# A change to a kernel

A Trainium2 kernel in raw Bass. Each change is traced through the code before it is run; then its result is given, and at the end why.

## The inputs

From the reference program:

~~~python
D_MODEL = 1024
BATCH = 1
SEQ = 512
DEPTH = 2
N_MIXERS = 2
N_MLA_LAYERS = (DEPTH + 1) // 2
N_DIFF_LAYERS = DEPTH // 2
MLA_NOPE = 128
MLA_ROPE = 64
MLA_V = 128
MLA_HEADS = D_MODEL // MLA_V
MLA_Q_LORA = 384
MLA_KV_LORA = 256
MLA_ROPE_THETA = 10000.0
DIFF_HEAD_DIM = 64
DIFF_HEADS = D_MODEL // (2 * DIFF_HEAD_DIM)
DIFF_ROT_DIM = DIFF_HEAD_DIM // 4
ROPE_THETA = 500000.0
D_FF = 4 * D_MODEL
Q_BLOCK = 128
DEEPNORM_ALPHA = (2 * DEPTH) ** 0.25
DEEPNORM_BETA = (8 * DEPTH) ** -0.25
LN_EPS = 1e-5
RMS_EPS = 1e-6
CHUNK = 64
FOX_HEADS = 8
FOX_HEAD_DIM = D_MODEL // FOX_HEADS
RET_HEADS = 4
RET_QK_DIM = D_MODEL // RET_HEADS
RET_V_DIM = 2 * D_MODEL // RET_HEADS
D_FF_2 = -(-8 * D_MODEL // (3 * 256)) * 256
ROPE_BASE = 10000.0
EPS = 1e-6
N_FOX_LAYERS = (DEPTH + 1) // 2
N_RET_LAYERS = DEPTH // 2
_drawn_inputs = setup_inputs
def setup_inputs(seed=0):
    out = dict(first_inputs(seed))
    for name, value in second_inputs(seed + 1).items():
        if name != "x":
            out[name + "_2"] = value
    return out
def setup_inputs(seed=0):
    import zlib
    import numpy as np
    out = dict(_drawn_inputs(seed))
    spreads = {}
    factors = {'mla_q_norm': 8.0,
     'mla_kv_norm': 8.0,
     'diff_lambda_q2': 8.0,
     'diff_subln': 5.651,
     'final_norm_2': 23.687,
     'norm_ffn_2': 2.692,
     'norm_mix_2': 2.89}
    for name, (base, spread) in spreads.items():
        noise = np.random.default_rng([zlib.crc32(name.encode()), seed]).standard_normal(out[name].shape)
        drawn = base * np.exp(spread * noise) if base else spread * noise
        out[name] = __import__('jax').numpy.asarray(drawn.astype(out[name].dtype))
    for name, factor in factors.items():
        out[name] = (out[name] * factor).astype(out[name].dtype)
    return out
~~~

## The kernel

This version passes the check below. Parts that the changes do not touch are left out, as marked.

~~~python
import math
from contextlib import ExitStack
import concourse.bass as bass
import numpy as np
from concourse import mybir
F32 = mybir.dt.float32
F32R = mybir.dt.float32r
I32 = mybir.dt.int32
ACT = mybir.ActivationFunctionType
ALU = mybir.AluOpType
AX = mybir.AxisListType.X
P = 128
T = 512
TT = T // P
# ... lines 15 to 27 left out
MLA_SCALE = (NOPE + ROPE) ** -0.5
DIFF_SCALE = 64 ** -0.5
FOX_SCALE = 128 ** -0.5
RET_SCALE = RDK ** -0.5
# ... lines 32 to 45 left out
TURN_AT = {0: (0, 0), 1: (1, 0), 3: (1, 384), 2: (2, 0)}
TURNED = {kb: 512 * b + c for kb, (b, c) in TURN_AT.items()}
PACKED = {q: P * (q * (q + 1) // 2) for q in range(TT)}
def score_tiles(t):
    tiles = []
    for bank, places in DIFF_SCORES if t == "diff" else PLAIN_SCORES:
# ... lines 52 to 67 left out
TAIL_BANK = (4, 5, 6, 7, 0, 1, 2, 3)
# ... lines 69 to 89 left out
DRAIN_BANK = {
# ... lines 91 to 101 left out
    bank = DRAIN_BANK[t][which][n]
    earlier = [y for y in DRAIN[t][:DRAIN[t].index((which, n))] if DRAIN_BANK[t][y[0]][y[1]] == bank]
# ... lines 104 to 123 left out
def value_bank(t, p, half):
    if t == "mla":
        return ((2, 3), (6, 4), (6, 5), (6, 5))[p][half]
    return (7, 5)[half] if p == 0 else (5, 6)[half]
# ... lines 128 to 175 left out
        last = PAIRS - 1
# ... lines 177 to 223 left out
INDEX = {name: n for n, (name, _) in enumerate(UNITS)}
BLOCK = {b: n + 1 for n, b in enumerate(BLOCKS)}
# ... lines 226 to 229 left out
for _n, (_name, _dmas) in enumerate(UNITS):
# ... lines 231 to 233 left out
ONCE_PER_HEAD = {"q_in": HEADS, "k_in": HEADS, "o_hi": HEADS, "o_lo": HEADS, "row_rec": TT * HEADS, "values": HEADS,
                 "turned": 3 * HEADS, "turned_in": 3 * HEADS, "probs": TT * HEADS, "v_in": TT * PAIRS}
# ... lines 236 to 246 left out
COUNTED = {f"{stage}_{event}": (f"{kind}_{event}", total * n)
           for kind, stages, events in SHARED for n, stage in enumerate(stages) for event, total in events.items()}
for _n, _stage in enumerate(("mla", "diff", "fox")):
# ... lines 250 to 259 left out
def after(names, by=1):
# ... lines 261 to 264 left out
def memory(nc, ctx, dram):
# ... lines 266 to 274 left out
    def upto(name, n):
        return sem(name), n + COUNTED.get(name, (name, 0))[1]
    m.sem, m.upto = sem, upto
    m.bank = [ctx.enter_context(nc.psum_tensor(f"bank{n}", [P, 512], F32)) for n in range(8)]
    m.w_raw, m.w_hi, m.w_lo = sb("w_raw", [P, 2, SLOT]), sb("w_hi", [P, 2, SLOT], F32R), sb("w_lo", [P, 2, SLOT], F32R)
    m.x = sb("x_residual", [P, TT, D])
    m.h_hi, m.h_lo = sb("h_hi", [P, KC, T], F32R), sb("h_lo", [P, KC, T], F32R)
    m.act_hi, m.act_lo = sb("act_hi", [P, 7, T], F32R), sb("act_lo", [P, 7, T], F32R)
    tok = sb("tokbuf", [P, KC * T])
# ... lines 284 to 286 left out
    m.decay_rows = tok[:, 0:RH * T]
    m.decay = m.decay_rows.rearrange("p (h t) -> p h t", h=RH)
    m.ret_angles = tok[:, 3 * D:4 * D]
    m.ret_cos, m.ret_sin = tok[:, 3 * D:3 * D + T], tok[:, 3 * D + T:4 * D]
    m.r_hi, m.r_lo = sb("split_hi", [P, 2048], F32R), sb("split_lo", [P, 2048], F32R)
    work = sb("work", [P, 8192])
    def view(at, n, a=None):
# ... lines 294 to 298 left out
    m.probs, m.probs2, m.turned = view(4096, 1280), view(5376, 1280), view(6656, 1280)
    m.tmp = view(3072, 1024, 2)
    m.rot_tmp = [tok[:, 512 * n:512 * n + 512] for n in range(2)]
    m.k_pe_tmp = [m.turned[:, 512 * n:512 * n + 512] for n in range(2)]
    m.diff_tmp = [tok[:, 512 * n:512 * n + 512] for n in range(4)]
# ... lines 304 to 309 stand in the diff
    m.silu, m.prod = view(0, 1024, 2), view(1024, 1024, 2)
    m.squares, m.centered = view(4096, D), view(4096 + D, 2 * D, 2)
    m.rb_q = tok[:, 1536:2048]
    m.pos, m.ang, m.turns = view(6656, 512), view(7168, 512), view(7680, 512)
    m.rb = sb("rstd_rows", [P, T])
    m.rope_cos, m.rope_sin = sb("rope_cos", [P, T]), sb("rope_sin", [P, T])
    m.ret_tmp = [tok[:, 2 * D:2 * D + T], tok[:, 2 * D + T:3 * D], m.rope_cos[:, :], m.rope_sin[:, :]]
    m.consts = sb("consts", [P, 6 * P + 4])
    m.ident, m.rope_cols, m.mask, m.tri = (m.consts[:, at:at + n] for at, n in ((0, P), (P, 4), (P + 4, T), (5 * P + 4, P)))
    m.ones = sb("ones", [P, P])
    m.cols = sb("cols", [P, NROWS])
# ... lines 321 to 329 left out
    m.wf_two, m.c_hi = m.r_hi[:, 0:128].rearrange("p (k n) -> p k n", k=KC), m.r_hi[:, 128:160].rearrange("p (t n) -> p t n", t=TT)
# ... lines 331 to 338 left out
def col(m, name, n):
    at = ROWS[name][0] + n
    return m.cols[:, at:at + 1]
def weight(m, names, width, kc):
    s = slot(names)
    return tuple(w[:, s, 0:width].rearrange("p (k n) -> p k n", k=kc) for w in (m.w_hi, m.w_lo))
def sp_program(m, sp):
    d, s = m.dram, m.sem
    def raw(names, at, width, kc=None):
        v = m.w_raw[:, slot(names), at:at + width]
        return v.rearrange("p (k n) -> p k n", k=kc) if kc else v
    def load(names, parts, i=None):
        if INDEX[names[0]] >= 2:
            sp.wait_ge(*m.upto("w_lo_ready", along(i, [QUARTERS * (INDEX[n] - 1) for n in names])))
        for dst, src in parts:
            sp.dma_start(dst, src).then_inc(s(f"w_landed{slot(names)}"), 16)
    def cols(w, first, n):
# ... lines 356 to 358 left out
    def wide(names, w, firsts, i=None):
        load(names, [(raw(names, 0, 2048, KC), cols(w, along(i, firsts) if i is not None else firsts[0], 256))], i)
    def tall(names, w, firsts, i=None):
        load(names, [(raw(names, 0, 2048, 2), rows(w, along(i, firsts) if i is not None else firsts[0], 2))], i)
    def x_tiles(*tiles):
        for t in tiles:
# ... lines 365 to 368 left out
    for part in range(QUARTERS):
        sp.dma_start(kv[:, 2 * part:2 * part + 2, :], cols(d["mla_w_dkv"][0], 0, 256)[:, 2 * part:2 * part + 2, :]).then_inc(s(f"kv{part}_in"), 16)
    x_tiles(2, 3)
    pe_cols = m.w_raw[:, slot(["pe"]), 0:2048].rearrange("p (k n) -> p k n", k=KC)
    load(["pe"], [(pe_cols[:, :, 0:64], cols(d["mla_w_dkv"][0], KVL, ROPE)),
                  (pe_cols[:, :, 64:128], cols(d["mla_w_dkv"][0], KVL, ROPE)),
                  (pe_cols[:, :, 128:256], cols(d["mla_w_dq"][0], 0, P))])
    for name, (at, n) in ROWS.items():
# ... lines 377 to 379 left out
    sp.dma_start(m.pos.bitcast(I32), d["positions"].broadcast_to([P, T])).then_inc(s("pos_in"), 16)
# ... lines 381 to 387 left out
    def mla_pair(p):
        n = [f"mla.p{p}"]
        uq = raw(n, 0, 1152, 3)
        parts = [(uq[:, :, at:at + width], cols(d["mla_w_uq"][0], p * 2 * (NOPE + ROPE) + first, width)) for at, first, width in
                 [(0, 0, NOPE), (NOPE, NOPE + ROPE, NOPE)] +
                 [(2 * NOPE + ROPE * j, NOPE + (NOPE + ROPE) * j, ROPE) for j in range(2)]]
        load(n, parts + [(raw(n, 1152, 1024, 2), cols(d["mla_w_ukv"][0], p * 512, 512))])
    mla_pair(0)
    for n, x in enumerate(("q1", "k1", "q2", "k2")):
        sp.dma_start(m.lam_in[:, n, :], d[f"diff_lambda_{x}"].broadcast_to([P, 64])).then_inc(s("lam_in"), 16)
    sp.dma_start(m.wf[:, :, :], cols(d["fox_w_in_2"][0], 3 * D, 8)).then_inc(s("wf_in"), 16)
# ... lines 399 to 443 left out
    def beside_ffn0():
        sp.wait_ge(*m.upto("mla_rope_made", 2))
        sp.wait_ge(*m.upto("ln0_done", TT))
        sp.dma_start(m.pos.bitcast(I32), d["positions"].broadcast_to([P, T])).then_inc(s("pos_in"), 16)
# ... lines 448 to 483 left out
        at = (lambda first, width: along(i, [first + width * h for h in hs]) if i is not None else first + width * hs[0])
# ... lines 485 to 502 left out
    for name, part, first in (("v10", 1, 2 * D), ("g00", 0, 4 * D), ("g10", 1, 4 * D)):
# ... lines 504 to 509 left out
    last = TT - 1
# ... lines 511 to 513 left out
    for part, ready in enumerate(("out_scaled", "out_normed")):
        sp.wait_ge(*m.upto(ready, (1, TT)[part]))
        cols = slice(512 * part, 512 * part + 512)
        sp.dma_start(d["out"][0, last * P:(last + 1) * P, cols], m.x[:, last, cols]).then_inc(s("out_stored"), 16)
# ... lines 518 to 524 left out
        for part in range(QUARTERS):
# ... lines 526 to 540 left out
    last = TT - 1
# ... lines 542 to 547 left out
    mm = m.nc.tensor.matmul
# ... lines 549 to 552 left out
        last = mm(out, lo, x[0][:, k, :], start=False, stop=k == kc - 1)
    last.then_inc(m.sem("blocks_done"), 1)
def pe_tokens(m, out, w, x, kc, t, n=256, c0=0, begin=True, end=True):
    mm = m.nc.tensor.matmul
# ... lines 557 to 560 left out
        last = mm(out, lo, w[0][:, k, c0:c0 + n], start=False, stop=end and k == kc - 1)
# ... lines 562 to 582 left out
def pe_input_blocks(m, pe, t, unit, half, banks, chunks=range(KC)):
    s, b, mm = m.sem, m.bank, m.nc.tensor.matmul
    w, cols = weight(m, [unit], 2048, KC), slice(256 * half, 256 * half + 256)
    def high(j, k, parts=(0, 1)):
        for part in parts:
# ... lines 588 to 615 left out
def pe_input(m, pe, t, made, source, added, count, unit, turned=False, beside=None, between=None):
# ... lines 617 to 623 left out
def pe_last_groups(m, pe, t, groups, beside, beside_at):
    s, mm = m.sem, m.nc.tensor.matmul
    names = [f"{t}.d{groups - 2}", f"{t}.d{groups - 1}"]
    base = KC * (groups - 2)
    for which, n in TAIL:
        at, w = 2 * ((groups - 2 + which) % 2), weight(m, [names[which]], 2048, 2)
        x, out, cols = (m.act_hi[:, at:at + 2, :], m.act_lo[:, at:at + 2, :]), m.bank[TAIL_BANK[n]][:, :], slice(512 * (n % 2), 512 * (n % 2) + 512)
# ... lines 631 to 638 left out
        if (which, n) == (1, 0):
            pe.wait_ge(*m.upto("w_hi_ready", INDEX[names[1]]))
            for k in range(2):
                mm(out, x[0][:, k, 0:P], w[0][:, k, cols], start=False, stop=False)
                mm(out, x[1][:, k, 0:P], w[0][:, k, cols], start=False, stop=False)
            for k in range(2):
                pe_weights(m, pe, [names[1]], None, 2 * k + 1)
                last = mm(out, x[0][:, k, 0:P], w[1][:, k, cols], start=False, stop=k == 1)
# ... lines 647 to 659 left out
        last = m.nc.tensor.matmul(out[:, t:t + 1], m.sq[:, chunk, t * P:(t + 1) * P], m.ones[:, 0:1], start=True, stop=True)
    return last
def pe_start(m, pe):
    s, b, nc, mm = m.sem, m.bank, m.nc, m.nc.tensor.matmul
# ... lines 664 to 676 left out
    def blocks(half, part, x, ready):
        tokens = slice(256 * half, 256 * half + 256)
# ... lines 679 to 727 left out
        last = mm(b[4][:, :], lo, m.h_hi[:, k, :], start=False, stop=k == KC - 1)
# ... lines 729 to 733 left out
def pe_turn(m, pe, t, head):
    s, b, nc = m.sem, m.bank, m.nc
    pe.wait_ge(*m.upto(f"{t}_probs", TT * head + TT))
    for kbs in ((0,), (1, 3), (2,)):
        for kb in kbs:
            bank, at = TURN_AT[kb]
            for q in range(kb, TT):
                src = m.probs[:, PACKED[q] + kb * P:PACKED[q] + kb * P + P]
                last = nc.tensor.transpose(b[bank][:, at + (q - kb) * P:at + (q - kb) * P + P], src, m.ident)
        last.then_inc(s(f"{t}_turned"), 1)
def pe_values(m, pe, t, head, out):
    s, mm = m.sem, m.nc.tensor.matmul
    j = head % 2
    if t == "diff":
        pe.wait_ge(*m.upto("diff_turned_in", 3 * head + 3))
        for q in range(TT):
            for kb in range(q + 1):
                at = TURNED[kb] + (q - kb) * P
# ... lines 752 to 757 stand in the diff
        last = mm(out[:, kb * P:T], m.v[:, kb, j * P:(j + 1) * P], m.turned[:, TURNED[kb]:TURNED[kb] + w],
                  start=n == 0, stop=n == 3, skip_group_check=True)
    last.then_inc(s(f"{t}_values"), 1)
def pe_scores(m, pe, t, head):
    s, b, mm = m.sem, m.bank, m.nc.tensor.matmul
    p, j = head // 2, head % 2
    first = 2 if head == 0 and t != "mla" else head + 1
    pe.wait_ge(*m.upto(f"{t}_q_in", first))
    pe.wait_ge(*m.upto(f"{t}_k_in", first))
    if t == "fox" and head == 0:
# ... lines 768 to 774 stand in the diff
            bank, at = places[q, n]
            w, half = (q + 1) * P, slice(64 * n, 64 * n + 64)
            if (q, n) == (1, 1):
                pe.wait_ge(*m.upto("diff_map0", TT * head + 1))
            mm(b[bank][:, at:at + w], m.q[half, j, q * P:(q + 1) * P], m.k[half, j, 0:w], start=True, stop=True)\
                .then_inc(s(f"diff_map{n}"), 1)
# ... lines 781 to 784 left out
    for q in range(TT):
        rows, w = slice(32 * q, 32 * q + 32), (q + 1) * P
# ... lines 787 to 790 left out
def pe_rotary_scores(m, pe, head):
    s, b, mm = m.sem, m.bank, m.nc.tensor.matmul
# ... lines 793 to 796 left out
    def rotary(q, side, start):
        rows, w = slice(64 * side, 64 * side + 64), (q + 1) * P
# ... lines 799 to 816 left out
def pe_output(m, pe, t, p, ns, heads=(0, 1)):
    s, b, mm = m.sem, m.bank, m.nc.tensor.matmul
    w = weight(m, [f"{t}.o{p}"], 2048, 2)
    banks, at = output_banks(t, p), output_slot(p)
    for n in ns:
        out, cols = b[banks[n % len(banks)]][:, :], slice(512 * (n % 2), 512 * (n % 2) + 512)
        for j in heads:
            hi, lo = (a[:, at + j, n // 2 * P:n // 2 * P + P] for a in (m.act_hi, m.act_lo))
            if j == 0 and n >= len(banks):
                pe.wait_ge(*m.upto(f"{t}_acc", KC * p + n - len(banks) + 1))
            mm(out, hi, w[0][:, j, cols], start=j == 0, stop=False)
            mm(out, hi, w[1][:, j, cols], start=False, stop=False)
            last = mm(out, lo, w[0][:, j, cols], start=False, stop=j == 1)
        if 1 in heads:
            last.then_inc(s("blocks_done"), 1)
def pe_pairs(m, pe, t, before_q=None, beside=None):
    s, b, mm = m.sem, m.bank, m.nc.tensor.matmul
# ... lines 834 to 839 stand in the diff
        wait("acc", KC * p + max(n for n in range(KC) if banks[n % len(banks)] == bank) + 1)
    def unit(x, p):
        return [f"mla.p{p}" if t == "mla" else f"{t}.{x}{p}"]
    def parts(x, p):
        sl = slot(unit(x, p))
        at, n, k = (0, 1152, 3) if x == "q" else (1152, 1024, 2)
        return tuple(w[:, sl, at:at + n].rearrange("p (k n) -> p k n", k=k) for w in (m.w_hi, m.w_lo))
    def queries(p, j):
# ... lines 848 to 854 left out
        if p and j == 0:
            wait("v_in", TT * p), wait("k_in", 2 * p)
# ... lines 857 to 869 left out
    def keys(p, j):
        out = b[key_bank(t, p, j)][:, :]
        if t == "mla":
# ... lines 873 to 875 left out
            elif p == PAIRS - 1 and j:
                wait("v_in", TT * p + 2)
# ... lines 878 to 890 left out
    def values(p, tile):
        out = b[value_bank(t, p, tile // 2)][:, 256 * (tile % 2):256 * (tile % 2) + 256]
        if t == "mla":
# ... lines 894 to 897 left out
            w = tuple(a.rearrange("p k (j n) -> p k j n", j=2)[:, :, :, NOPE:NOPE + MV] for a in parts("k", p))
# ... lines 899 to 909 left out
        elif tile == 2 and (p or t != "fox"):
            wait("k_in", 2 * p + 2 if p else 1)
        pe_tokens(m, out, weight(m, unit("v", p), 2048, KC), h, KC, tile).then_inc(s("blocks_done"), 1)
    def head_values(head):
        p = head // 2
        wait("v_in", TT * p + TT)
# ... lines 916 to 928 left out
    def output(p, ns):
        if 0 in ns:
            pe_weights(m, pe, [f"{t}.o{p}"])
            wait("v_in", TT * min(p + 2, PAIRS))
# ... lines 933 to 946 left out
    def block(which, n, heads=(0, 1)):
        p = PAIRS - 1
        if which == 0 and n == 0:
            pe_weights(m, pe, [f"{t}.o{p - 1}"])
            wait("v_in", TT * p + 2)
            wait("o_lo", 2 * p)
        if which == 0 and n == 1 and t == "mla":
            wait("v_in", TT * PAIRS)
# ... lines 955 to 964 left out
        w, at = weight(m, [f"{t}.o{p - 1 + which}"], 2048, 2), output_slot(p - 1 + which)
        out, cols = b[DRAIN_BANK[t][which][n]][:, :], slice(512 * (n % 2), 512 * (n % 2) + 512)
# ... lines 967 to 1142 left out
    s, b, mm, nc = m.sem, m.bank, m.nc.tensor.matmul, m.nc
# ... lines 1144 to 1180 left out
        at = 2 * (gs[0] % 2)
# ... lines 1182 to 1188 left out
                .then_inc(m.sem("blocks_done"), 1)
# ... lines 1190 to 1211 left out
        at = 2 * (gs[0] % 2)
# ... lines 1213 to 1219 left out
                .then_inc(m.sem("blocks_done"), 1)
# ... lines 1221 to 1238 left out
    s, b, mm, nc = m.sem, m.bank, m.nc.tensor.matmul, m.nc
# ... lines 1240 to 1399 left out
def act_split(m, act, names, i=None):
# ... lines 1401 to 1405 left out
    m.nc.scalar.activation(m.w_hi[:, sl, 0:width], m.w_raw[:, sl, 0:width], ACT.Copy).then_inc(m.sem("w_hi_ready"), 1)
def act_rope(m, act, t, steps):
    s, run = m.sem, m.nc.scalar.activation
# ... lines 1409 to 1411 left out
    run(m.rope_sin[:, :], m.ang, ACT.Sin, scale=m.rope_cols[:, c + 1:c + 2]).then_inc(s(f"{t}_rope_made"), 1)
    run(m.turns, m.ang, ACT.Abs).then_inc(s(f"{t}_rope_abs"), 1)
    act.wait_ge(*m.upto(f"{t}_rope_abs", 1))
    run(m.rope_cos[:, :], m.turns, ACT.Sin, scale=-1.0, bias=m.eps[:, 2:3]).then_inc(s(f"{t}_rope_made"), 1)
def act_start(m, act):
    s, b, run = m.sem, m.bank, m.nc.scalar.activation
# ... lines 1418 to 1421 left out
    run(m.cols[:, :], b[7][:, 0:NROWS], ACT.Copy).then_inc(s("cols_in"), 1)
    def latent(n, bank, name, part, gain, at):
# ... lines 1424 to 1426 left out
        run(m.act_hi[:, n, :], bank[:, :], ACT.Copy, scale=col(m, gain, at)).then_inc(s("lat_hi"), 1)
# ... lines 1428 to 1435 left out
    run(m.rb[:, :], b[6][:, :], ACT.Sqrt, scale=1 / KVL, bias=m.eps[:, 1:2]).then_inc(s("lat_std"), 1)
    run(m.std[:, 0:TT], b[7][:, 0:TT], ACT.Sqrt, scale=1 / KVL, bias=m.eps[:, 1:2]).then_inc(s("lat_std"), 1)
# ... lines 1438 to 1440 left out
    run(m.rb_q, b[0][:, :], ACT.Sqrt, scale=1 / QL, bias=m.eps[:, 1:2]).then_inc(s("lat_std"), 1)
def act_high(m, act, t, half):
    for j in range(4):
        act.wait_ge(*m.upto(f"{t}_h_turned", 4 * half + j + 1))
        m.nc.scalar.activation(m.h_hi[:, 2 * j:2 * j + 2, 256 * half:256 * half + 256],
                               m.bank[4 + j][:, :].rearrange("p (k t) -> p k t", k=2), ACT.Copy).then_inc(m.sem(f"{t}_h_hi"), 1)
def act_std(m, act, t, tile, eps, bias=0.0):
    s, run = m.sem, m.nc.scalar.activation
    run(m.squares, m.x[:, tile, :], ACT.Square, bias=bias, accum_out=m.x_sq[:, tile:tile + 1]).then_inc(s(f"{t}_sq"), 1)
    act.wait_ge(*m.upto(f"{t}_sq", tile + 1))
    run(m.x_std[:, tile:tile + 1], m.x_sq[:, tile:tile + 1], ACT.Sqrt, scale=1 / D, bias=m.eps[:, eps:eps + 1]).then_inc(s(f"{t}_std"), 1)
def act_layernorm(m, act, t, to, first, second):
# ... lines 1453 to 1455 left out
    def scale(tile):
        if to == "fox":
            act.wait_ge(*m.upto(f"{t}_done", tile + 1))
            act_std(m, act, "fox", tile, 1)
    deviation(0), deviation(1), scale(0), scale(1)
# ... lines 1461 to 1469 left out
    scale(2), scale(3)
    act_high(m, act, to, 1)
def act_rms(m, act, t, added, complete, first, second):
    def scale(tile):
        act.wait_ge(*m.upto(added, complete[tile]))
        act_std(m, act, t, tile, 1)
    scale(0), scale(1)
# ... lines 1477 to 1479 left out
    scale(2), scale(3)
    act_split(m, act, [second])
    act_high(m, act, t, 1)
def act_pairs(m, act, t):
    s, b, run = m.sem, m.bank, m.nc.scalar.activation
    def exps(head):
        maps = 2 if t == "diff" else 1
        for nth, (q, n, *_) in enumerate(score_tiles(t)):
            w, row = (q + 1) * P, slice(maps * q + n, maps * q + n + 1)
            out = (m.probs, m.probs2)[n][:, PACKED[q]:PACKED[q] + w]
            act.wait_ge(*m.upto(f"{t}_neg_max", TT * maps * head + nth + 1))
            run(out, out, ACT.Exp, scale=-1.0, bias=m.neg_max[:, row], accum_out=m.row_sum[:, row]).then_inc(s(f"{t}_exps"), 1)
# ... lines 1492 to 1498 stand in the diff
        if t == "diff":
            if head:
                act.wait_ge(*m.upto("diff_o_rstd", head))
            for q in range(TT):
                tile = slice(q * P, (q + 1) * P)
# ... lines 1504 to 1506 left out
            for q in range(TT):
                run(m.o_std[:, q:q + 1], m.o_sq[:, q:q + 1], ACT.Sqrt, scale=1 / P, bias=m.o_eps[:, head % 2, q:q + 1]).then_inc(s("diff_o_std"), 1)
        else:
            run(m.act_hi[:, output_slot(head // 2) + head % 2, :], out[:, :], ACT.Copy).then_inc(s(f"{t}_o_hi"), 1)
    def head_hi(head):
        if t == "diff":
            act.wait_ge(*m.upto("diff_o_turned", head + 1))
            run(m.act_hi[:, output_slot(head // 2) + head % 2, :], b[values_bank(head)][:, :], ACT.Copy, scale=m.lam[:, 6:7])\
                .then_inc(s("diff_o_hi"), 1)
    def values(p, half):
        names = [f"mla.p{p}" if t == "mla" else f"{t}.v{p}"]
        for tile in (2 * half, 2 * half + 1):
            part = tile | 1
# ... lines 1520 to 1526 stand in the diff
        act.wait_ge(*m.upto("mla_pe_in", p + 1))
        for j in range(2):
            src, dst = slice(64 * j, 64 * j + 64), slice(64 - 64 * j, 128 - 64 * j)
            run(m.q_pe_swap[dst, :], m.q_pe[src, :], ACT.Copy).then_inc(s("mla_pe_swapped"), 1)
    def project_first():
# ... lines 1532 to 1547 left out
    def project_and_attend(p):
        a, c = 2 * p - 2, 2 * p - 1
        if t == "mla":
            turned(a)
# ... lines 1552 to 1554 left out
            turned(c)
# ... lines 1556 to 1559 left out
        else:
            if p > 1:
                split(f"{t}.k{p}")
            turned(a)
# ... lines 1564 to 1568 left out
            turned(c)
# ... lines 1570 to 1574 left out
    def last_rotary_pair():
        p = PAIRS - 1
        a, c = 2 * p, 2 * p + 1
        turned(a - 2)
# ... lines 1579 to 1581 left out
        turned(a - 1)
# ... lines 1583 to 1588 left out
        turned(a)
        head_out(a)
        exps(c)
        turned(c)
        head_out(c)
    def last_pair():
        p = PAIRS - 1
        a, c = 2 * p, 2 * p + 1
        turned(a - 2)
# ... lines 1598 to 1601 left out
        turned(a - 1)
# ... lines 1603 to 1607 left out
        turned(a)
# ... lines 1609 to 1612 left out
        turned(c)
# ... lines 1614 to 1621 left out
def act_fox_gates(m, act, split_v, split_q):
    s, b, run = m.sem, m.bank, m.nc.scalar.activation
    split_v()
    act.wait_ge(*m.upto("fox_rows", 1))
    run(m.tmp[0:16, 0, :], b[4][0:16, :], ACT.Copy).then_inc(s("fox_rows_in"), 1)
# ... lines 1627 to 1630 left out
    run(e, e, ACT.Exp, scale=-1.0).then_inc(s("fox_gate_steps"), 1)
# ... lines 1632 to 1634 left out
def act_fox_sums(m, act):
    s, run = m.sem, m.nc.scalar.activation
    act.wait_ge(*m.upto("fox_c_turned", 1))
    run(m.c_rows, m.bank[0][:, :], ACT.Copy, scale=-1.0).then_inc(s("fox_c_high"), 1)
    act.wait_ge(*m.upto("sel_in", 16))
    run(m.sel_r[:, :, :], m.sel[:, :, :], ACT.Copy).then_inc(s("fox_sel"), 1)
def act_relu_mlp(m, act, t):
    s, b, run = m.sem, m.bank, m.nc.scalar.activation
# ... lines 1643 to 1669 left out
def act_swiglu(m, act, t):
    s, b, run = m.sem, m.bank, m.nc.scalar.activation
# ... lines 1672 to 1679 left out
    def up(gs, i=None):
        act_split(m, act, after([f"{t}.u{g}" for g in gs]), i)
        for j in range(2):
# ... lines 1683 to 1685 left out
            run(m.act_hi[:, 2 * (gs[0] % 2) + j, :], m.prod[:, j, :], ACT.Copy).then_inc(s(f"{t}_a_hi"), 1)
# ... lines 1687 to 1695 left out
def act_retention(m, act):
    s, b, run = m.sem, m.bank, m.nc.scalar.activation
    def step(i, hs, project, attend, write=True):
# ... lines 1699 to 1702 left out
        def decays_high():
            for n, (at, w) in enumerate(RA_PARTS):
                left_before("decayed", TT, RA_READY[n])
                run(m.ra_hi[:, at:at + w], m.ra[:, at:at + w], ACT.Copy).then_inc(s("ret_ra_hi"), 1)
# ... lines 1707 to 1722 left out
        if attend:
            for c in range(4):
# ... lines 1725 to 1727 left out
                run(m.act_hi[:, c if project else RET_SLOTS[c], :], b[2 + c][:, :], ACT.Copy).then_inc(s("ret_o_hi"), 1)
# ... lines 1729 to 1751 left out
def act_end(m, act):
    s, run, complete = m.sem, m.nc.scalar.activation, tiles_complete(G2)
# ... lines 1754 to 1756 left out
    last = TT - 1
# ... lines 1758 to 1764 left out
    run(m.x_std[:, row], m.x_sq[:, row], ACT.Sqrt, scale=1 / D, bias=m.x_sum[:, 1:2]).then_inc(s("out_std"), 1)
    act.wait_ge(*m.upto("out_rstd", TT))
    act.wait_ge(*m.upto("out_gained", 1))
    run(m.x[:, last, 0:512], m.x[:, last, 0:512], ACT.Copy, scale=m.x_rstd[:, row]).then_inc(s("out_scaled"), 1)
def act_program(m, act):
# ... lines 1770 to 1775 left out
    run = m.nc.scalar.activation
# ... lines 1777 to 1782 left out
    run(m.wf_two[:, :, 0:8], m.wf[:, :, :], ACT.Copy).then_inc(s("fox_wf_hi"), 1)
# ... lines 1784 to 1808 left out
    for part in TWO_PI:
        done(v.scalar_tensor_tensor(out=m.ang, in0=m.turns, scalar=-part, in1=m.ang, op0=ALU.mult, op1=ALU.add))
    done(v.tensor_scalar(m.ang, m.ang, -3.1415925, 3.1415925, ALU.max, ALU.min))
def dve_start(m, dve):
# ... lines 1813 to 1817 left out
    for part in range(QUARTERS):
        dve.wait_ge(*m.upto(f"kv{part}_in", 16))
        at = slice(512 * part, 512 * part + 512)
# ... lines 1821 to 1824 left out
    def latent(n, bank, gain, at):
        dve.wait_ge(*m.upto("lat_sq", n + 1))
        v.scalar_tensor_tensor(out=m.act_lo[:, n, :], in0=bank[:, :], scalar=col(m, gain, at), in1=m.act_hi[:, n, :].bitcast(F32),
                               op0=ALU.mult, op1=ALU.subtract).then_inc(s("lat_lo"), 1)
# ... lines 1829 to 1836 left out
    turned, crossed = m.k_pe_tmp
    v.tensor_tensor(turned[0:64, :], b[2][0:64, :], m.rope_cos[0:64, :], ALU.mult).then_inc(s("k_pe_steps"), 1)
    for src, dst in ((slice(32, 64), slice(0, 32)), (slice(0, 32), slice(32, 64))):
        v.tensor_tensor(crossed[dst, :], b[2][src, :], m.rope_sin[src, :], ALU.mult).then_inc(s("k_pe_steps"), 1)
    dve.wait_ge(*m.upto("k_pe_steps", 3))
    for side in range(2):
        v.tensor_tensor(m.k_pe[64 * side:64 * side + 64, :], turned[0:64, :], crossed[0:64, :], ALU.add).then_inc(s("k_pe_in"), 1)
# ... lines 1844 to 1853 left out
def dve_add_block(m, dve, t, n, bank, names, part, i, steps, first, sums=False, before=None):
# ... lines 1855 to 1866 left out
def dve_low(m, dve, t, half):
    for j in range(4):
        dve.wait_ge(*m.upto(f"{t}_h_hi", 4 * half + j + 1))
        hi, lo = (h[:, 2 * j:2 * j + 2, 256 * half:256 * half + 256] for h in (m.h_hi, m.h_lo))
        m.nc.vector.tensor_tensor(lo, m.bank[4 + j][:, :].rearrange("p (k t) -> p k t", k=2), hi.bitcast(F32), ALU.subtract)\
# ... lines 1872 to 1883 left out
def dve_layernorm(m, dve, add, added, complete, t, rows, to):
    s, v = m.sem, m.nc.vector
    def center(tile):
        add(tile)
        dve.wait_ge(*m.upto(added, complete[tile]))
        at = slice(2 * tile, 2 * tile + 1), slice(2 * tile + 1, 2 * tile + 2)
# ... lines 1890 to 1903 left out
    def scale(tile):
        if to == "fox":
            dve_rms_tile(m, dve, "fox", tile, m.normed[:, tile % 2, :], 1)
    center(0), center(1), finish(0), finish(1), scale(0), scale(1), center(2)
    dve_low(m, dve, to, 0)
    center(3), finish(2), finish(3), scale(2), scale(3)
    dve_low(m, dve, to, 1)
def dve_rms(m, dve, add, t, rows):
    def scale(tile):
        dve_rms_tile(m, dve, t, tile, m.normed[:, tile % 2, :], rows)
    add(0), add(1), scale(0), scale(1), add(2)
    dve_low(m, dve, t, 0)
    add(3), scale(2), scale(3)
# ... lines 1917 to 1923 left out
def dve_pairs(m, dve, t, end):
    s, b, v = m.sem, m.bank, m.nc.vector
    maps = 2 if t == "diff" else 1
    def maxima(head):
        for nth, (q, n, bank, at, _) in enumerate(score_tiles(t)):
            w, row = (q + 1) * P, slice(maps * q + n, maps * q + n + 1)
            if t == "diff":
                for a_map in range(2):
                    if DIFF_READY[bank][a_map]:
                        dve.wait_ge(*m.upto(f"diff_map{a_map}", TT * head + DIFF_READY[bank][a_map]))
            else:
                if t == "mla" and head % 2:
                    dve.wait_ge(*m.upto("mla_scores", TT * (head // 2) + q + 1))
                elif t == "mla":
                    dve.wait_ge(*m.upto(f"mla_scores{ROT_ROWS[q]}", head + ROT_READY[q]))
                else:
                    dve.wait_ge(*m.upto("fox_scores", TT * head + q + 1))
            v.tensor_tensor_reduce((m.probs, m.probs2)[n][:, PACKED[q]:PACKED[q] + w], b[bank][:, at:at + w], m.mask[:, T - w:T], -1.0, -MASKED,
                                   ALU.add, ALU.min, m.neg_max[:, row]).then_inc(s(f"{t}_neg_max"), 1)
    def normalize(head, nths=range(TT)):
        for nth in nths:
            q, exps = query_tiles(t)[nth]
            dve.wait_ge(*m.upto(f"{t}_exps", TT * maps * head + exps))
            rec, out = m.row_rec[:, q:q + 1], m.probs[:, PACKED[q]:PACKED[q] + (q + 1) * P]
            v.reciprocal(rec, m.row_sum[:, maps * q + maps - 1:maps * q + maps]).then_inc(s(f"{t}_row_rec"), 1)
            dve.wait_ge(*m.upto(f"{t}_row_rec", TT * head + nth + 1))
            if t == "diff":
                ratio = m.row_rec[:, TT + q:TT + q + 1]
                v.scalar_tensor_tensor(out=ratio, in0=rec, scalar=m.lam[:, 5:6], in1=m.row_sum[:, 2 * q:2 * q + 1], op0=ALU.mult, op1=ALU.mult)\
                    .then_inc(s("diff_ratio"), 1)
                dve.wait_ge(*m.upto("diff_ratio", TT * head + nth + 1))
                v.scalar_tensor_tensor(out=out, in0=m.probs2[:, PACKED[q]:PACKED[q] + (q + 1) * P], scalar=ratio, in1=out, op0=ALU.mult, op1=ALU.add)\
                    .then_inc(s("diff_probs"), 1)
                if nth == TT - 1:
                    first = m.row_sum[:, :].rearrange("p (q n) -> p q n", n=2)[:, :, 0]
                    v.scalar_tensor_tensor(out=m.o_eps[:, head % 2, :], in0=first, scalar=RMS_EPS, in1=first, op0=ALU.mult, op1=ALU.mult)\
# ... lines 1960 to 1965 stand in the diff
        name = f"mla.p{p}" if t == "mla" else f"{t}.{x}{p}"
        dve.wait_ge(*m.upto("blocks_done", BLOCK[name, f"{x}{j}" if t == "mla" else j]))
        bank = b[(query_bank if x == "q" else key_bank)(t, p, j)]
        out = m.q if x == "q" else m.k
        if p and j:
            if t == "diff":
                for a_map in range(2):
                    dve.wait_ge(*m.upto(f"diff_map{a_map}", TT * 2 * p))
            elif t == "mla":
                scored(p)
            else:
                dve.wait_ge(*m.upto("fox_scores", TT * 2 * p))
        n = 2 * p + j
        if t == "diff":
            scale = DIFF_SCALE if x == "q" else 1.0
            swapped, turned = (m.diff_tmp[2 * (x == "k") + e] for e in range(2))
            if n:
                dve.wait_ge(*m.upto(f"diff_{x}_in", n))
            steps = f"diff_{x}_steps"
            v.scalar_tensor_tensor(out=turned, in0=bank[:, :], scalar=scale, in1=m.rope_cos[:, :],
                                   op0=ALU.mult, op1=ALU.mult).then_inc(s(steps), 1)
            v.stream_shuffle(swapped, bank[:, :], ROT_SWAP).then_inc(s(steps), 1)
            dve.wait_ge(*m.upto(steps, 3 * n + 2))
            v.scalar_tensor_tensor(out=swapped, in0=swapped, scalar=scale, in1=m.rope_sin[:, :], op0=ALU.mult, op1=ALU.mult).then_inc(s(steps), 1)
            dve.wait_ge(*m.upto(steps, 3 * n + 3))
            v.tensor_tensor(out[:, j, :], turned, swapped, ALU.add).then_inc(s(f"diff_{x}_in"), 1)
        elif t == "fox":
            v.tensor_scalar(out[:, j, :], bank[:, :], FOX_SCALE if x == "q" else 1.0, None, ALU.mult).then_inc(s(f"fox_{x}_in"), 1)
        else:
            rows = m.rb_q if x == "q" else m.rb[:, :]
            scale = 1.0 if x == "k" else MLA_SCALE
            v.scalar_tensor_tensor(out=out[:, j, :], in0=bank[:, :], scalar=scale, in1=rows, op0=ALU.mult, op1=ALU.mult)\
                .then_inc(s(f"{t}_{x}_in"), 1)
    def rotate(p):
        bank, (turned, crossed) = b[rotated_bank(p)][:, :], m.rot_tmp
# ... lines 2001 to 2006 left out
        v.tensor_tensor(turned, bank, m.rope_cos[:, :], ALU.mult).then_inc(s("mla_pe_steps"), 1)
        for at, to in ((0, 32), (32, 0), (64, 96), (96, 64)):
            src, dst = slice(at, at + 32), slice(to, to + 32)
            v.tensor_tensor(crossed[dst, :], b[rotated_bank(p)][src, :], m.rope_sin[src, :], ALU.mult).then_inc(s("mla_pe_steps"), 1)
    def join_rotated(p):
        turned, crossed = m.rot_tmp
# ... lines 2013 to 2015 left out
        v.tensor_tensor(m.q_pe, turned, crossed, ALU.add).then_inc(s("mla_pe_in"), 1)
# ... lines 2017 to 2035 left out
    def head_low(head):
        dve.wait_ge(*m.upto(f"{t}_o_hi", head + 1))
        at, out = output_slot(head // 2) + head % 2, b[values_bank(head)]
        if t == "diff":
            v.scalar_tensor_tensor(out=m.act_lo[:, at, :], in0=out[:, :], scalar=m.lam[:, 6:7], in1=m.act_hi[:, at, :].bitcast(F32),
                                   op0=ALU.mult, op1=ALU.subtract).then_inc(s("diff_o_lo"), 1)
        else:
            v.tensor_tensor(m.act_lo[:, at, :], out[:, :], m.act_hi[:, at, :].bitcast(F32), ALU.subtract).then_inc(s(f"{t}_o_lo"), 1)
# ... lines 2044 to 2046 left out
    def project_first():
        if t == "mla":
            dve.wait_ge(*m.upto("lat_rows", 1))
            take("k", 0, 0), rows_of_queries(), take("k", 0, 1), rope_of_queries()
            dve.wait_ge(*m.upto("masks_in", 16))
            take("q", 0, 0), rotate(0), join_rotated(0), take("q", 0, 1)
        elif t == "fox":
            dve_fox_gates(m, dve, take)
        else:
            take("q", 0, 0), take("q", 0, 1), take("k", 0, 0), take("k", 0, 1)
        maxima(0)
        if t == "mla":
# ... lines 2059 to 2064 stand in the diff
            take("q", p, 0)
        if t == "mla":
            if p > 1:
                take("k", p, 0)
            maxima(c)
            if p == 1:
                take("k", p, 1), normalize(c), head_low(a), take("q", p, 1), rotate(p), join_rotated(p)
            else:
# ... lines 2073 to 2079 stand in the diff
        maxima(c + 1)
        for n in range(KC):
            added(p - 1, n)
            if n in NORMALIZED_AFTER[t][p - 1]:
                normalize(c + 1, [NORMALIZED_AFTER[t][p - 1].index(n)])
    def drained(which, n):
        before = DRAIN_COUNT[t][0, n] if which and n not in SUMMED[t] else KC * (PAIRS - 3) + n + 1
        dve_add_block(m, dve, t, n, b[DRAIN_BANK[t][which][n]], [f"{t}.o{PAIRS - 2 + which}"], n, None, None, False,
                      which == 1 and t in POST_NORMED, before)
    def last_rotary_pair():
        p = PAIRS - 1
        a, c = 2 * p, 2 * p + 1
        take("q", p, 0), take("k", p, 0)
        maxima(a - 1), take("q", p, 1), normalize(a - 1), head_low(a - 2), rotate(p), join_rotated(p), head_low(a - 1)
        maxima(a), normalize(a), take("k", p, 1)
        drained(0, 0), drained(0, 1), drained(0, 2), head_low(a)
        maxima(c), normalize(c, [0, 1, 2]), drained(0, 3), normalize(c, [3])
        drained(0, 4), drained(0, 5), head_low(c)
        end(by_tile(ROW_ADDS, lambda n: drained(1, n)), drain_complete(t))
    def last_pair():
        p = PAIRS - 1
        a, c = 2 * p, 2 * p + 1
        take("q", p, 0)
        if t == "diff":
# ... lines 2104 to 2112 stand in the diff
            head_low(a), drained(0, 1), drained(0, 2), head_low(c), drained(0, 3)
        end(by_tile(ROW_ADDS, lambda n: drained(1, n)), drain_complete(t))
    project_first()
    project_and_attend(1), project_and_attend(2)
    if t == "mla":
# ... lines 2118 to 2121 left out
def dve_fox_gates(m, dve, take):
    s, b, v = m.sem, m.bank, m.nc.vector
    v.memset(m.c_cols, 0.0).then_inc(s("fox_c_clear"), 1)
    take("q", 0, 0), take("q", 0, 1)
# ... lines 2126 to 2134 left out
    v.scalar_tensor_tensor(out=e, in0=u, scalar=-1.0, in1=e, op0=ALU.add, op1=ALU.subtract).then_inc(s("fox_log1p"), 1)
# ... lines 2136 to 2139 left out
    v.scalar_tensor_tensor(out=log_f, in0=z, scalar=0.0, in1=ln, op0=ALU.min, op1=ALU.subtract).then_inc(s("fox_log1p"), 1)
    dve.wait_ge(*m.upto("fox_log1p", 5))
    v.tensor_tensor(log_f, log_f, e, ALU.add).then_inc(s("fox_log_f"), 1)
    take("k", 0, 0)
# ... lines 2144 to 2151 left out
    v.tensor_tensor(strips[:, :, :, 8:16], sums.unsqueeze(2).to_broadcast([P, TT, 4, 8]), high, ALU.subtract).then_inc(s("fox_c_cols"), 1)
    take("k", 0, 1)
def dve_lambda(m, dve):
# ... lines 2155 to 2163 left out
    v.tensor_tensor(m.lam[:, 4:5], m.lam[:, 2:3], m.lam[:, 3:4], ALU.subtract).then_inc(s("lam_steps"), 1)
# ... lines 2165 to 2171 left out
def dve_relu_mlp(m, dve, t, norm, end):
    s, b, v = m.sem, m.bank, m.nc.vector
    def up(gs, i=None):
        for j in range(2):
# ... lines 2176 to 2180 left out
            v.tensor_tensor(m.act_lo[:, at, :], m.square[:, j, :], m.act_hi[:, at, :].bitcast(F32), ALU.subtract).then_inc(s(f"{t}_a_lo"), 1)
# ... lines 2182 to 2200 left out
def dve_swiglu(m, dve, t, end):
    s, b, v = m.sem, m.bank, m.nc.vector
    def up(gs, i=None):
        at = 2 * (gs[0] % 2)
        for j in range(2):
# ... lines 2206 to 2212 left out
            v.tensor_tensor(m.act_lo[:, at + j, :], m.prod[:, j, :], m.act_hi[:, at + j, :].bitcast(F32), ALU.subtract)\
# ... lines 2214 to 2226 left out
def dve_retention(m, dve, end):
    s, b, v = m.sem, m.bank, m.nc.vector
    def step(i, hs, project, attend, write=True):
        def left_before(sem, per, more):
            dve.wait_ge(*m.upto(f"ret_{sem}", along(i, [per * (x - 1) + more for x in hs])))
        def take(x):
            out, scale = (m.q, 1.0) if x == "q" else (m.k, RET_SCALE)
            t = m.ret_tmp
            steps = s(f"ret_{x}_steps")
            def before(n):
                dve.wait_ge(steps, along(i, [3 * h + n for h in hs]))
            if x == "k":
                dve.wait_ge(*m.upto("ret_q_roped", along(i, [h + 1 for h in hs])))
            elif hs[0]:
                dve.wait_ge(*m.upto("ret_k_roped", along(i, hs)))
            for j in range(2):
                dve.wait_ge(*m.upto("blocks_done", block_done(i, [f"ret.{x}{h}" for h in hs], j)))
                bank = b[2 + j] if hs[0] == 0 and x == "k" else b[j]
                v.scalar_tensor_tensor(out=t[j], in0=bank[:, :], scalar=scale, in1=m.ret_cos, op0=ALU.mult, op1=ALU.mult).then_inc(steps, 1)
                v.scalar_tensor_tensor(out=t[2 + j], in0=bank[:, :], scalar=scale, in1=m.ret_sin, op0=ALU.mult, op1=ALU.mult)\
                    .then_inc(s(f"ret_{x}_in"), 1)
            dve.wait_ge(*m.upto(f"ret_{x}_in", along(i, [2 * h + 2 for h in hs])))
            before(2)
            v.tensor_tensor(out[:, 0, :], t[0], t[3], ALU.subtract).then_inc(steps, 1)
            v.tensor_tensor(out[:, 1, :], t[2], t[1], ALU.add).then_inc(s(f"ret_{x}_roped"), 1)
            before(3)
        if attend:
            head = along(i, [h - 1 for h in hs]) if hs[0] > 1 else hs[0] - 1
            for n, kb in enumerate((0, 1, 3, 2)):
# ... lines 2256 to 2259 left out
                v.tensor_tensor(m.ra[:, TURNED[kb]:TURNED[kb] + w], b[2 + bank][:, at:at + w], decay, ALU.mult).then_inc(s("ret_decayed"), 1)
# ... lines 2261 to 2267 left out
        def low(c, at):
            left_before("o_hi", 4, c + 1)
            v.tensor_tensor(m.act_lo[:, at, :], b[2 + c][:, :], m.act_hi[:, at, :].bitcast(F32), ALU.subtract).then_inc(s("ret_o_lo"), 1)
# ... lines 2271 to 2329 left out
def dve_end(m, dve, add):
    s, v = m.sem, m.nc.vector
    last = TT - 1
    row = slice(last, last + 1)
    def scale(tile):
# ... lines 2335 to 2348 left out
def dve_program(m, dve):
# ... lines 2350 to 2360 left out
    m.nc.vector.tensor_tensor(m.wf_two[:, :, 8:16], m.wf[:, :, :], m.wf_two[:, :, 0:8].bitcast(F32), ALU.subtract).then_inc(m.sem("fox_wf_lo"), 1)
# ... lines 2362 to 2385 left out
    at = np.arange(P)
# ... lines 2387 to 2398 left out
        for part in range(2):
# ... lines 2400 to 2424 left out
~~~

## The check

Each version is built for the chip and then run in the instruction-level simulator with its race detector on. The run must end, and the outputs must be finite and agree with the reference within bounds. A version can fail by a data race, a semaphore race, a deadlock, NaN or inf, wrong values, a read of memory that it has not written, or a refusal by the build. The simulator fills memory that was never written with NaN and refuses most reads of bytes that still belong to an earlier tile.

## Change 1, to the kernel above

~~~diff
--- before.py
+++ after.py
@@ -304,6 +304,8 @@
     m.sel = view(5376, 1024, 8)
     m.sel_r, m.c_rows = m.act_hi[:, 2:4, :].rearrange("p a (b n) -> p (a b) n", n=P), m.act_hi[:, 4, :]
     m.ry, m.rg, m.ra = view(2048, 2048, TT), view(4096, 2048, TT), view(6144, 1280)
+    m.fox_turned = tuple(r[:, 0:1280] for r in (m.r_hi, m.r_lo))
+    m.fox_v = tuple([r[:, 1280 + 256 * n:1536 + 256 * n] for n in range(3)] + [m.act_lo[:, 4, at:at + 256]] for r, at in ((m.r_hi, 0), (m.r_lo, 256)))
     m.rv_hi, m.rv_lo = (r[:, :].rearrange("p (t d) -> p t d", t=TT) for r in (m.r_hi, m.r_lo))
     m.ra_hi, m.ra_lo = (a[:, 4:7, :].rearrange("p a b -> p (a b)") for a in (m.act_hi, m.act_lo))
     m.relu, m.square = view(0, 1024, 2), view(1024, 1024, 2)
@@ -752,6 +754,18 @@
                 last = mm(out[:, q * P:(q + 1) * P], m.turned[:, at:at + P], m.v[:, kb, j * P:(j + 1) * P], start=kb == 0, stop=kb == q)
         last.then_inc(s("diff_values"), 1)
         return
+    if t == "fox":
+        pe.wait_ge(*m.upto("fox_v_lo", TT * (head // 2) + TT))
+        for part in range(2):
+            for n, kb in enumerate((0, 1, 3, 2)):
+                pe.wait_ge(*m.upto("fox_turned_lo" if part else "fox_turned_in", 3 * head + (1, 2, 2, 3)[n]))
+                w, cols = T - kb * P, slice(j * P, (j + 1) * P)
+                turned = m.fox_turned[part][:, TURNED[kb]:TURNED[kb] + w]
+                last = mm(out[:, kb * P:T], m.fox_v[0][kb][:, cols], turned, start=part == 0 and n == 0, stop=part == 1 and n == 3, skip_group_check=True)
+                if part == 0:
+                    mm(out[:, kb * P:T], m.fox_v[1][kb][:, cols], turned, start=False, stop=False, skip_group_check=True)
+        last.then_inc(s("fox_values"), 1)
+        return
     for n, kb in enumerate((0, 1, 3, 2)):
         pe.wait_ge(*m.upto(f"{t}_turned_in", 3 * head + (1, 2, 2, 3)[n]))
         w = T - kb * P
@@ -768,7 +782,7 @@
         pe.wait_ge(*m.upto("fox_c_high", 1))
         pe.wait_ge(*m.upto("fox_sel", 1))
     if head:
-        pe.wait_ge(*m.upto(f"{t}_turned_in", 3 * head))
+        pe.wait_ge(*m.upto("fox_turned_lo" if t == "fox" else f"{t}_turned_in", 3 * head))
     if t == "diff":
         places = {(q, n): (bank, at) for q, n, bank, at, _ in score_tiles("diff")}
         for q, n in DIFF_ISSUE:
@@ -834,6 +848,8 @@
     h = (m.h_hi, m.h_lo)
     q_lat, kv_lat = (m.act_hi[:, 2:5, :], m.act_lo[:, 2:5, :]), (m.act_hi[:, 0:2, :], m.act_lo[:, 0:2, :])
     def wait(event, n):
+        if t == "fox" and event == "v_in":
+            event = "v_lo"
         pe.wait_ge(*m.upto(f"{t}_{event}", n))
     def output_added(p, bank):
         banks = output_banks(t, p)
@@ -1492,7 +1508,8 @@
     def turned(head):
         for n, w in enumerate((512, 512, 256)):
             act.wait_ge(*m.upto(f"{t}_turned", 3 * head + n + 1))
-            run(m.turned[:, 512 * n:512 * n + w], b[n][:, 0:w], ACT.Copy).then_inc(s(f"{t}_turned_in"), 1)
+            out = m.fox_turned[0] if t == "fox" else m.turned
+            run(out[:, 512 * n:512 * n + w], b[n][:, 0:w], ACT.Copy).then_inc(s(f"{t}_turned_in"), 1)
     def head_out(head):
         act.wait_ge(*m.upto(f"{t}_values", head + 1))
         out = b[values_bank(head)]
@@ -1520,7 +1537,7 @@
             act.wait_ge(*m.upto("blocks_done", BLOCK[names[0], f"v{part}" if t == "mla" else part]))
             src = b[value_bank(t, p, half)][:, 256 * (tile % 2):256 * (tile % 2) + 256]
             scale = m.rcol[:, tile:tile + 1] if t == "mla" else 1.0
-            run(m.v[:, tile, :], src, ACT.Copy, scale=scale).then_inc(s(f"{t}_v_in"), 1)
+            run(m.fox_v[0][tile] if t == "fox" else m.v[:, tile, :], src, ACT.Copy, scale=scale).then_inc(s(f"{t}_v_in"), 1)
     def split(name):
         act_split(m, act, [name])
     def swap_sides(p):
@@ -1960,6 +1977,16 @@
                         .then_inc(s("diff_o_eps"), 1)
             else:
                 v.tensor_scalar(out, out, rec, None, ALU.mult).then_inc(s(f"{t}_probs"), 1)
+    def turned_low(head):
+        for n, w in enumerate((512, 512, 256)):
+            dve.wait_ge(*m.upto("fox_turned_in", 3 * head + n + 1))
+            at = slice(512 * n, 512 * n + w)
+            v.tensor_tensor(m.fox_turned[1][:, at], b[n][:, 0:w], m.fox_turned[0][:, at].bitcast(F32), ALU.subtract).then_inc(s("fox_turned_lo"), 1)
+    def values_low(p):
+        for tile in range(TT):
+            dve.wait_ge(*m.upto("fox_v_in", TT * p + tile + 1))
+            src = b[value_bank("fox", p, tile // 2)][:, 256 * (tile % 2):256 * (tile % 2) + 256]
+            v.tensor_tensor(m.fox_v[1][tile], src, m.fox_v[0][tile].bitcast(F32), ALU.subtract).then_inc(s("fox_v_lo"), 1)
     def scored(p):
         dve.wait_ge(*m.upto("mla_scores", TT * p))
     def take(x, p, j):
@@ -2059,6 +2086,8 @@
             normalize(0), take("q", 1, 0), take("k", 1, 0)
         else:
             normalize(0)
+            if t == "fox":
+                values_low(0)
     def project_and_attend(p):
         a, c = 2 * p - 2, 2 * p - 1
         if t != "mla" or p > 1:
@@ -2073,7 +2102,8 @@
                 head_low(a), take("q", p, 1), normalize(c), take("k", p, 1), rotate(p), join_rotated(p)
             head_low(c)
         elif t == "fox":
-            head_low(a), maxima(c), take("q", p, 1), take("k", p, 0), normalize(c), take("k", p, 1), head_low(c)
+            turned_low(a), head_low(a), maxima(c), take("q", p, 1), take("k", p, 0), normalize(c), take("k", p, 1)
+            turned_low(c), head_low(c), values_low(p)
         else:
             maxima(c), take("q", p, 1), head_norm(a), take("k", p, 0), normalize(c), take("k", p, 1)
             head_low(a), head_norm(c), head_low(c)
@@ -2104,9 +2134,12 @@
             maxima(a - 1), head_norm(a - 2), normalize(a - 1), take("k", p, 0), head_low(a - 2), take("q", p, 1)
             maxima(a), head_norm(a - 1), normalize(a), take("k", p, 1), head_low(a - 1), maxima(c)
         else:
-            head_low(a - 2), maxima(a - 1), normalize(a - 1), take("k", p, 0), take("q", p, 1)
-            head_low(a - 1), maxima(a), normalize(a), take("k", p, 1), maxima(c)
-        normalize(c), drained(0, 0)
+            turned_low(a - 2), head_low(a - 2), maxima(a - 1), normalize(a - 1), take("k", p, 0), take("q", p, 1)
+            turned_low(a - 1), head_low(a - 1), maxima(a), normalize(a), take("k", p, 1), turned_low(a), values_low(p), maxima(c)
+        normalize(c)
+        if t == "fox":
+            turned_low(c)
+        drained(0, 0)
         if t == "diff":
             drained(0, 1), head_norm(a), head_norm(c), drained(0, 2), head_low(a), drained(0, 3), head_low(c), drained(0, 4)
         else:
~~~

### Trace

1. Hunks in order.
 - Memory: `m.fox_turned` is columns 0:1280 of `r_hi`/`r_lo`. `m.fox_v` is columns 1280:2048 of each for tiles 0-2, with tile 3 in `act_lo[:, 4, 0:256]` (high) and `[256:512]` (low).
 - `pe_values`: a fox branch of three products, waiting on `fox_v_lo`, `fox_turned_in` and `fox_turned_lo`.
 - `pe_scores`: fox waits `fox_turned_lo` at 3*head.
 - `pe_pairs.wait`: fox `v_in` becomes `v_lo`.
 - ACT `turned` and `values`: new destinations.
 - DVE: `turned_low` and `values_low` are defined, then called in the first, middle and last pairs.

2. Are the views legal? `r_hi` is [128, 2048] F32R. Tile 2 ends at 1536+512 = 2048 and the turned part ends at 1280, so nothing overlaps. The generator parses as (list + list) per `r, at`. `r_hi`, `r_lo` and `act_lo` are all created above the new lines. No SBUF is added.

3. Are the operands legal? Both matmul sides are F32R, as in the other split products. ACT Copy writes F32R as `act_split` does. DVE subtracts `.bitcast(F32)` highs and takes one PSUM input, within the limit of one such input per VectorE instruction. GpSimd is not involved.

4. Do other fox users hold these bytes? `wf_two` is `r_hi[:, 0:128]` and `c_hi` is 128:160. `turned(0)` overwrites 0:512. Scores of head 0 wait `fox_c_high`, which follows the gate matmuls and the `c_turned` transposes; `turned(0)` follows those scores through max, exp, probs and transpose. Values of pair 0 may land earlier, but they start at column 1280. Those reads are finished before the overwrite.

5. Is `act_lo` slot 4 free? `c_rows` occupies `act_hi` slot 4 and `sel_r` slots 2 and 3 while scores run. `output_slot` is left out; head outputs use the same slot number in `act_hi` and `act_lo`, so an output of pairs 0 to 2 in slot 4 would already destroy `c_rows` while scores still need it. No printed fox line uses `act_lo` 4.

6. The PE sum, head 0: n=0 has kb=0, w=512, columns 0:512, `start=True`, so the whole bank is cleared and written. kb=1 reads 512:896, kb=3 896:1024, kb=2 1024:1280, with waits 1,2,2,3 matching ACT chunks 512, 512, 256. Part 0 adds v_hi·t_hi and v_lo·t_hi; part 1 adds v_hi·t_lo. The omitted term is lo·lo. `last` is the final part 1 matmul, and the increment sits on it; the Trainium skill's TensorE page states that matmuls complete in program order. The sum is complete.

7. Counts: `turned_low` adds 3 per head, so head 7 ends at 24 and `pe_values(7)` waits 3*7+3 = 24. `values_low` adds 4 per pair; pair 3 ends at 16 and heads 6 and 7 wait 16. The new names fall back to `(name, 0)` in `upto`. The body of `sem` is left out.

8. Can PE overwrite banks 0-2 while DVE reads them? Scores of head h wait 3*h lows, which covers all chunks of head h-1. `output(0)` waits `v_lo` 8, and `values_low(1)` stands after `turned_low(1)` on DVE. `block(0,0)` waits `v_lo` 14, after `turned_low(6)`. After `pe_values(7)` all 24 lows are done. The VectorE queue is strict FIFO and the next op starts after the pipe empties, so a DVE increment also shows that earlier DVE reads finished. Projection banks for queries and keys are left out, so any `turned_in` wait among them cannot be checked.

9. Can the value banks be overwritten? Every printed `wait("v_in", …)` inside `pe_pairs` now means `v_lo`: `queries(1,0)` waits 4, `output(0)` 8, `block` 14. Tile order matches, so 14 means tiles 0 and 1 of pair 3 have been read by DVE.

10. Overwriting the halves: `values_low(1)` follows `head_low(1)`, which needs `fox_o_hi` 2 and so `fox_values` 2; pair 0's values are no longer read. In the last pair `values_low(3)` follows `head_low(5)`. For the turned part, `pe_values(h)` waits the last low before its final matmul, and ACT writes for h+1 wait `fox_turned` increments, DVE writes ACT's `fox_turned_in`. If the PE issues turn(h+1) after values(h), as scores, turn, values per head imply, the write is ordered; the old `m.turned` needed the same order.

11. Deadlock? First trip: DVE does `maxima(0)`, `normalize(0)`, `values_low(0)`, then `take("q",1,0)`; queries(1,0) waits `v_lo` 4, already earlier on DVE. Middle, p=2: `turned_low(2)` precedes `maxima(3)`, and scores(3) wait 9; `values_low(2)` precedes `maxima(4)`, and PE values tile 2 wait `k_in` 6, supplied earlier by `take("k",2,1)`. Last: `take("k",3,1)` gives `k_in` 8, then `turned_low(6)`, `values_low(3)`, `maxima(7)`; scores(7) wait 21, supplied. A cycle would arise if ACT issued `exps(2)` before `values(1,·)`, `exps(4)` before `values(2,·)`, or `exps(7)` before `values(3,·)`. Those ACT lines are left out. No printed wait closes a cycle.

12. Two engines on one PSUM bank: tiles 0 and 1 share a value bank. After `fox_v_in` 1, DVE may read columns 0:256 while ACT reads 256:512. The Trainium skill's PSUM page counts read against read on one bank as a collision on the chip. Does something order them? ACT waits the odd tile's block, so PE is out of that bank, but `values_low` waits only `tile + 1`. The order is therefore open for even tiles. In pair 0 DVE first runs `normalize(0)`; in the other pairs it arrives after `head_low(c)` or `turned_low(6)`, so overlap there depends on timing. Both accesses are reads of disjoint columns, so no value depends on their order; whether the simulator's detector reports a pair of reads is not settled by the printed lines.

13. Weighing: arithmetic, counts, write order and frees close. The riskiest new access is `turned_low` reading banks 0-2 after ACT, closed by `pe.wait_ge(*m.upto("fox_turned_lo" …, 3 * head))`. The remaining risks are the read-read overlap of step 12, a possible bank conflict, and the unseen ACT order. The forecast is a pass, with the bank conflict as the leading alternative.

Verdict before the run: it passes the check (chance of passing: 64 in 100).

### Result

The version failed with a data race.

~~~text
PsumBankConflict: PSUM bank conflict (core 0): DVE READ(bank5) and the earlier Activation READ(bank5) both use PSUM bank 5, partitions 0-31, and nothing orders them: the earlier instruction is Activation instruction #619 and engine DVE is only synchronized with Activation instructions through #618.
Prior Instruction I-1788 : ACT Activation wait:S[blocks_done]>=472 out=[dt.float32r@split_hi_set+1536:[[2048, 128], [1, 256]]] in=[dt.float32@bank5_set+256:[[512, 128], [1, 256]], 0, 1, 0] func=ActivationFunctionType.Copy  update:S[softmax_v_in]++1
Current Instruction I-14367 : DVE TensorTensor wait:S[softmax_v_in]>=37 out=[dt.float32r@split_lo_set+1280:[[2048, 128], [1, 256]]] in=[dt.float32@bank5_set:[[512, 128], [1, 256]], dt.float32@split_hi_set+1280:[[2048, 128], [1, 256]]] op=AluOpType.subtract  update:S[fox_v_lo]++1
~~~

## Trying a fix

Step 12 of the trace found this fault. DVE's wait at 37 is 32 + 4 + 1, tile 0 of pair 1, while ACT #619 still copies tile 1 (`split_hi`+1536) from bank 5. The increment of tile 1 has to be awaited before either DVE read of that bank.

~~~diff
--- before.py
+++ after.py
@@ -1985,5 +1985,5 @@
     def values_low(p):
         for tile in range(TT):
-            dve.wait_ge(*m.upto("fox_v_in", TT * p + tile + 1))
+            dve.wait_ge(*m.upto("fox_v_in", TT * p + (tile | 1) + 1))
             src = b[value_bank("fox", p, tile // 2)][:, 256 * (tile % 2):256 * (tile % 2) + 256]
             v.tensor_tensor(m.fox_v[1][tile], src, m.fox_v[0][tile].bitcast(F32), ALU.subtract).then_inc(s("fox_v_lo"), 1)
~~~

Tiles 0 and 1 now wait for count 2 of their pair and tiles 2 and 3 for count 4, so both ACT copies from a bank precede DVE's reads. ACT already waits for the odd tile's block before the even copy, so a new wait cycle is unlikely. `turned_low` has one ACT copy per bank and needs no such change. A pass is likelier than not; left-out bank reuse or ACT order in later pairs may hide another fault. Chance of passing: 74 in 100.

The patched version deadlocked.

~~~text
DeadlockException: Deadlock detected!
simulate(): machine quiescent with 31 timeline(s) still parked — deadlock:
  core 0 I-14605: parked on SemWait { wait: SyncWait { sync_type: semaphore, id: 143, ant_name: Some("softmax_v_in"), wait_mode: sem_ge_imm, wait_value: Some(48), wait_reg: None }, receive_overhead_ns: 7 }
  core 0 I-14607: parked on DeviceAcquire { device: Engine { engine: DVE, component: WAIT_STAGE }, role: OTHER, parts: DeviceParts { mask: 65535, mode: 0 } }
  core 0 I-14609: parked on DeviceAcquire { device: Engine { engine: DVE, component: WAIT_STAGE }, role: OTHER, parts: DeviceParts { mask: 65535, mode: 0 } }
  core 0 I-14611: parked on DeviceAcquire { device: Engine { engine: DVE, component: WAIT_STAGE }, role: OTHER, parts: DeviceParts { mask: 65535, mode: 0 } }
[cut]
~~~

### A second try, on top of the first

The bank conflict on bank 5 is gone, and a fault of the same change that it hid now shows. The message, cut after four timelines, parks DVE on `softmax_v_in` at 48 = 32 + 16: the second half of `values_low(3)`. In `last_pair` the change put that call before `maxima(c)`. The copies of tiles 2 and 3 therefore likely stand behind `exps(7)` on ACT, which needs `fox_neg_max` from `maxima(7)`, or their PE blocks stand behind other work that DVE feeds later. Tiles 0 and 1 passed at 46, and `block(0, 0)` waits for 14 lows, so they stay put. Tiles 2 and 3 have to be read after `maxima(c)` and `normalize(c)`, yet before `turned_low(c)`, because `head_values(6)` waits for `fox_v_lo` 16. Pairs 0 to 2 got past their calls.

~~~diff
--- before.py
+++ after.py
@@ -1983,6 +1983,6 @@
             at = slice(512 * n, 512 * n + w)
             v.tensor_tensor(m.fox_turned[1][:, at], b[n][:, 0:w], m.fox_turned[0][:, at].bitcast(F32), ALU.subtract).then_inc(s("fox_turned_lo"), 1)
-    def values_low(p):
-        for tile in range(TT):
+    def values_low(p, tiles=range(TT)):
+        for tile in tiles:
             dve.wait_ge(*m.upto("fox_v_in", TT * p + (tile | 1) + 1))
             src = b[value_bank("fox", p, tile // 2)][:, 256 * (tile % 2):256 * (tile % 2) + 256]
@@ -2136,8 +2136,8 @@
         else:
             turned_low(a - 2), head_low(a - 2), maxima(a - 1), normalize(a - 1), take("k", p, 0), take("q", p, 1)
-            turned_low(a - 1), head_low(a - 1), maxima(a), normalize(a), take("k", p, 1), turned_low(a), values_low(p), maxima(c)
+            turned_low(a - 1), head_low(a - 1), maxima(a), normalize(a), take("k", p, 1), turned_low(a), values_low(p, (0, 1)), maxima(c)
         normalize(c)
         if t == "fox":
-            turned_low(c)
+            values_low(p, (2, 3)), turned_low(c)
         drained(0, 0)
         if t == "diff":
~~~

DVE now feeds `exps(7)` and `fox_probs` before it asks for 48, so the cycle opens, while the total of 16 lows and their tile order stay the same. `scores(7)` needs `fox_turned_lo` 21, already given. The main risk is `turned_low(c)` before `drained(0, 0)` and `head_low(a)`: a left-out PE wait on either of them ahead of `pe_turn` for head 7 would deadlock again, and drain blocks may reuse banks 0 to 2 too early. Chance of passing: 66 in 100.

The patched version passed the check.

The run confirms that the bank conflict and the deadlock are gone, though the patched version was not run on a chip. The patch cures both and keeps all 16 lows; it gives up overlap of DVE's tile 0 and tile 2 reads with ACT's odd copies. The second cause guessed at left-out PE and ACT lines. Its "have to be read after `maxima(c)` and `normalize(c)`" goes too far: no printed line or run shows that `normalize(c)` must come first. That the reads must stand before `turned_low(c)` rests on left-out PE lines too: `head_values(6)` does wait for `fox_v_lo` 16, but its place ahead of `pe_turn` for head 7 is not printed.

## Why change 1 failed

The deciding rule, in the message and on the Trainium skill's PSUM page alike, is that two engines may not use one bank and quadrant unordered, reads included, whatever the columns. Before the change ACT alone read fox's value tiles out of their banks, so DVE had no read of those tiles to set beside ACT's copies.

A chip would be harmed if the reads overlapped: the PSUM page reports collisions for ScalarE reads against VectorE reads, with wrong data. This kernel on a chip: not run.

The second fault has its own rule: an in-order engine may not wait for an event that cannot come before one of its own later instructions. In the failing version tile 3 of `values_low(3)` already asks for all four copies of pair 3 ahead of `maxima(7)`, so the cycle was there before the first patch, which only let the run reach it. Whether it closes through `exps(7)` on ACT or through PE rests on left-out lines.

The trace in hindsight. Step 12 found the exact place and then let it go. It wrote that "`values_low` waits only `tile + 1`" and that the order was "open for even tiles", but excused it because "no value depends on their order" and left the detector's view of two reads unsettled. Step 13 then ranked this open order below a pass.

Neither excuse holds. The PSUM page cited in that step says colliding reads raise an error and mostly return wrong data, even at disjoint columns. Arriving after `head_low(c)` did not order pair 1's reads, as the message shows. Whether the waits of `turned_low(6)` order those of pair 3 rests on left-out ACT lines; neither call waits on the odd tile's copy itself. Setting `tile + 1` beside `value_bank`'s `tile // 2` would have shown it: one increment covers half of a bank that ACT reads twice.

Step 11 named the right question, whether ACT issues `exps(7)` before `values(3,·)`, and left it open. The deadlock shows that pair 3's last value copies could not come while DVE stood ahead of `maxima(7)`; the patched version, which moves those two reads behind it and behind `normalize(7)`, ran to its end.

Step 8 also overstated VectorE: an instruction that is not held may start before the earlier ones finish, so "the next op starts after the pipe empties" is too broad. The failure does not rest on it.

To carry over. When VectorE is given a new read of a PSUM bank that ScalarE evacuates in several pieces, check that every ScalarE access to the same bank and quadrant is ordered against that read, before it or after it, and not just the copy of the piece being read; two reads at disjoint columns still conflict. Where VectorE waits, check that the awaited access does not itself need something VectorE issues later.
